# A change to a kernel

A Trainium2 kernel in raw Bass. Each change is traced through the code before it is run; then its result is given, and at the end why.

## The inputs

From the reference program:

~~~python
D_MODEL = 1024
BATCH = 1
SEQ = 256
DEPTH = 2
EPS = 1e-6
GRID_W = 64
D_MIX = D_MODEL
HEAD_DIM = 64
ATT_HEADS = (D_MIX // 2) // HEAD_DIM
ATT_KV_HEADS = 2
ATT_GROUP = ATT_HEADS // ATT_KV_HEADS
ATT_WIDTH = ATT_HEADS * HEAD_DIM
KV_WIDTH = ATT_KV_HEADS * HEAD_DIM
ATT_SCALE = HEAD_DIM ** -0.5
Q_BLOCK = 128
ROPE_THETA = 10000.0
ROPE_AXIS_DIM = HEAD_DIM // 2
HGRN_WIDTH = D_MIX // 4
HGRN_DK = 64
HGRN_DV = 64
HGRN_HEADS = HGRN_WIDTH // HGRN_DV
HGRN_CHUNK = 16
CONV_WIDTH = D_MIX - ATT_WIDTH - HGRN_WIDTH
CONV_KERNEL = 31
CONV_PAD = (CONV_KERNEL - 1) // 2
D_FF = 4 * D_MODEL
IN_COLS = ATT_WIDTH + 2 * KV_WIDTH + 5 * HGRN_WIDTH + 2 * CONV_WIDTH
N_A_LAYERS = DEPTH // 2
N_B_LAYERS = DEPTH - N_A_LAYERS
DN_ALPHA = (2.0 * DEPTH) ** 0.25
DN_BETA = (8.0 * DEPTH) ** -0.25
LN_EPS = 1e-5
HEAD_NORM_EPS = 1e-6
MIX_WIDTH = D_MODEL
MEM_LEN = 256
MEM_HEADS = 4
MEM_HEAD_DIM = D_MODEL // 16
MEM_WIDTH = MEM_HEADS * MEM_HEAD_DIM
GLA_HEADS = 4
GLA_GATE_RANK = 16
def setup_inputs(seed=0):
    out = dict(first_inputs(seed))
    for name, value in second_inputs(seed + 1).items():
        if name != "x":
            out[name + "_2"] = value
    return out
def setup_inputs(seed=0):
    import zlib
    import numpy as np
    out = dict(_drawn_inputs(seed))
    spreads = {}
    factors = {'q_norm': 5.952,
     'k_norm': 6.797,
     'conv_ln_b': 4.442,
     'a_b_gate_2': 8.0,
     'a_norm_g_2': 21.918}
    for name, (base, spread) in spreads.items():
        noise = np.random.default_rng([zlib.crc32(name.encode()), seed]).standard_normal(out[name].shape)
        drawn = base * np.exp(spread * noise) if base else spread * noise
        out[name] = jnp.asarray(drawn.astype(out[name].dtype))
    for name, factor in factors.items():
        out[name] = (out[name] * factor).astype(out[name].dtype)
    return out
~~~

## The kernel

This version passes the check below. Parts that the changes do not touch are left out, as marked.

~~~python
from contextlib import ExitStack
import numpy as np
import concourse.bass as bass
from concourse import mybir
F32 = mybir.dt.float32
BF16 = mybir.dt.bfloat16
F32R = mybir.dt.float32r
I32 = mybir.dt.int32
U32 = mybir.dt.uint32
ALU = mybir.AluOpType
ACT = mybir.ActivationFunctionType
AX = mybir.AxisListType
P = 128
TOK = 256
# ... lines 15 to 20 left out
HEAD = 64
EPS = 1e-6
LN_EPS = 1e-5
HEADS = 4
# ... lines 25 to 31 stand in the diff
GLA_H, GLA_K, GLA_V, GLA_C = 4, 96, 192, 64
MEM_H = 4
SLOT_H = 6
GROUPS = 3
# ... lines 36 to 78 left out
for _n, _w in (("ident", 128), ("iota", 128), ("zero", 128), ("blk", 128), ("ones", 128), ("rot", 128),
# ... lines 80 to 82 left out
N_CONST = _c
PAR = {}
_c = 0
for _n, _w in (("norm_mix", 8), ("norm_mlp", 8), ("qg", 1), ("kg", 1), ("ng", 2), ("cw", 62), ("cb", 2),
# ... lines 87 to 93 left out
    def mark(self, ins, s=None, n=1):
        s = self.own if s is None else s
        self.count[s.name] = self.count.get(s.name, 0) + n
        ins.then_inc(s, n)
        return self.count[s.name]
    def step(self, ins, s=None):
        s = self.own if s is None else s
        self.eng.wait_ge(s, self.mark(ins, s))
def build(nc, stream, x_in, mem_in, const_in, par_in, lb_in, par2_in, wg2_in, mask_in, lev_in, rows_in, sk_in, out):
    ctx = ExitStack()
    with ctx:
        sems = {}
        def sem(name):
            if name not in sems:
                sems[name] = ctx.enter_context(nc.semaphore(name))
            return sems[name]
# ... lines 110 to 124 left out
        CST = at("cst", [P, N_CONST])
        SMALL = at("small", [P, 112])
# ... lines 127 to 140 left out
        AC = at("ac", [P, 2 * TOK])
        EG = at("eg", [P, 2 * TOK])
        UP = at("up", [P, 2, TOK + 2 * CONV_PAD])
        W = at("w", [P, 2 * TOK])
# ... lines 145 to 150 left out
        DG = at("dg", [P, DIAGS, P])
# ... lines 152 to 171 left out
        def cst(name):
            a, b = CONST[name]
            return CST[:, a:b]
        def par(l, name, i=0, n=1):
            c = PAR[name][0] + i
            return PR[:, l, c:c + n]
# ... lines 178 to 188 left out
        both = cursor[0]
# ... lines 190 to 271 left out
        PS = [ctx.enter_context(nc.psum_tensor(f"lin{i}", [P, 512], F32)) for i in range(4)]
        M = [ctx.enter_context(nc.psum_tensor(f"m{i}", [P, 512], F32)) for i in range(4)]
        SB, TB2, OB2 = [M[0], M[1], PS[0]], [PS[2], PS[3]], [M[2], M[3]]
# ... lines 275 to 282 left out
                read_out[HP_FIRST[l] + N_IN + N_OUT + 1 + N_UP + i] = False
            for i in range(N_DENSE):
                read_out[HP_DENSE[l] + i] = False
        def reads_before(i):
# ... lines 287 to 292 stand in the diff
            sp.dma_start(X[:], x_in.rearrange("(t p) d -> p t d", p=P)).then_inc(sem("x_loaded"), 16)
            for i in range(SLOTS):
                if i == 1:
                    sp.wait_ge(sem("x_loaded"), 16)
# ... lines 297 to 308 left out
        def eight_heads_act(act, a, l, extra, between):
            def exps(n):
# ... lines 311 to 315 left out
                for qt in range(2):
                    ins = act.activation(PM[:, n % 3, qt, :], SB[n % 3][:, 256 * qt:256 * qt + 256], ACT.Exp, scale=HEAD ** -0.5,
                                         bias=SMALL[:, c + 2 + qt:c + 3 + qt], accum_out=SMALL[:, c + 4 + qt:c + 5 + qt])
                a.mark(ins, sem("exp_ready"))
            def out_(n):
                act.wait_ge(sem("pv_done"), 8 * l + n + 1)
                o = 64 * (n // 4)
                a.mark(act.activation(MIXF[o:o + 64, n % 4, :], OB2[n % 2][o:o + 64, 0:256], ACT.Copy), sem("o_ready"))
            exps(0)
            exps(1)
            for n in range(8):
# ... lines 327 to 330 left out
                a.mark(act.activation(flat(PT[:, n % 2, :, :]), TB2[n % 2][:], ACT.Copy), sem("pt_ready"))
# ... lines 332 to 339 left out
        def attention_act(act, a, g0, heads, scale, dst, part, PM=PM, PT=PT, between=lambda n: None, panel=lambda n: None):
            def tail(n):
                g = g0 + n
                act.wait_ge(sem("pt_done"), g + 1)
                a.mark(act.activation(flat(PT[:, g % 2, :, :]), M[2][:], ACT.Copy), sem("pt_ready"))
# ... lines 345 to 347 left out
                a.mark(act.activation(dst(n), M[3][o:o + 64, 0:256], ACT.Copy), sem("o_ready"))
            for n in range(heads):
# ... lines 350 to 354 left out
                for qt in range(2):
                    ins = act.activation(PM[:, g % 2, qt, :], M[g % 2][:, 256 * qt:256 * qt + 256], ACT.Exp,
                                         scale=scale, bias=SMALL[:, c + 2 + qt:c + 3 + qt], accum_out=SMALL[:, c + 4 + qt:c + 5 + qt])
# ... lines 358 to 366 left out
        def _(act):
            a = Steps(act, sem("act_step"))
            nxt = [0]
            def hi(i, it=0):
# ... lines 371 to 373 left out
                act.activation(HI[i % SLOTS][:], RAW[:, i % SLOTS, :], ACT.Copy).then_inc(hi_ready, 1)
# ... lines 375 to 378 left out
            def xh_evict(inst, gain=None):
                for kp in range(4):
                    act.wait_ge(sem("t_done"), 4 * inst + kp + 1)
                    if gain is None:
                        ins = act.activation(flat(XH[:, 2 * kp:2 * kp + 2, :]), M[kp][:], ACT.Copy)
                    else:
                        act.activation(XH[:, 2 * kp, :], M[kp][:, 0:256], ACT.Copy, scale=gain(2 * kp))
                        ins = act.activation(XH[:, 2 * kp + 1, :], M[kp][:, 256:512], ACT.Copy, scale=gain(2 * kp + 1))
                    a.mark(ins, sem("xh_ready"))
            def rstd(out_, in_, n, eps, signal=None):
                a.step(act.activation(out_, in_, ACT.Ln, scale=1.0 / n, bias=eps))
                a.step(act.activation(out_, out_, ACT.Exp, scale=-0.5), signal)
            def sigmoid(t, signal):
                a.step(act.activation(t, t, ACT.Ln, bias=1.0))
                a.mark(act.activation(t, t, ACT.Exp, scale=-1.0), signal)
# ... lines 394 to 397 left out
            act.dma_start(CST[:], const_in).then_inc(sem("cst_loaded"), 16)
# ... lines 399 to 403 left out
            def mem_evict(g):
                i = HP_MEM[g]
                act.wait_ge(hp_used, i + 1)
                act.activation(KVM[g][:], PS[i % 4][:], ACT.Copy).then_inc(bank_free[i % 4], 1)
# ... lines 408 to 410 left out
            for l in range(DEPTH):
# ... lines 412 to 422 left out
                xh_evict(2 * l, lambda k: par(l, "norm_mix", k))
                if l == 0:
                    hi_to(h0 + 3)
                else:
# ... lines 427 to 436 stand in the diff
                    rstd(flat(QK3[:])[:, 512 * j:512 * j + n], M[2][:, 0:n], HEAD, EPS, sem("qrs_ready"))
                for u in range(N_IN):
                    hi_to(h0 + u + 4)
                    i = h0 + u
                    act.wait_ge(hp_used, i + 1)
                    b = PS[i % 4]
                    if u == 4:
                        if l > 0:
                            act.wait_ge(sem("kvm_stored"), 32)
                        act.activation(QK[:, 4, :], b[:, 0:256], ACT.Copy)
                        ins = act.activation(flat(VA[:]), b[:, 256:512], ACT.Copy)
                    elif u in (2, 3, 8):
                        ins = act.activation(EG[:] if u == 8 else E[:, u - 2, :], b[:], ACT.Exp, scale=-1.0)
                    elif u in (5, 6):
                        ins = act.activation(flat(QK[:, 2 * u - 10:2 * u - 8, :]), b[:], ACT.Copy)
                    else:
                        ins = act.activation({0: flat(VR[:]), 1: Q[:], 7: AC[:], 9: GT[:]}[u], b[:], ACT.Copy)
                    ins.then_inc(bank_free[i % 4], 1)
                    if u in (2, 3, 8):
                        evicted(act, i)
                        sigmoid(EG[:] if u == 8 else E[:, u - 2, :], sem("gates_ready"))
                    if u == 5:
                        diags(0, DIAGS)
                    if u == 7:
                        qk_rstd(0)
                        qk_rstd(1)
                    if u == 8:
                        qk_rstd(2)
# ... lines 465 to 479 stand in the diff
                        rstd(XX[:, 1, 0:256], PS[1][:, 256:512], 256, EPS, sem("crs_ready"))
                    elif n == 5:
                        act.wait_ge(sem("cy_ready"), l + 1)
                        a.step(act.activation(EG[:], AC[:], ACT.Exp, scale=-1.0))
                        sigmoid(EG[:], sem("ceg_ready"))
                    elif n == 6:
                        act.wait_ge(sem("mix_ready"), l + 1)
                        a.mark(act.activation(flat(XH[:, 4:8, :]), flat(MIXF[:, 4:8, :]), ACT.Copy), sem("mixh_ready"))
                eight_heads_act(act, a, l, more_diags, conv_silu)
                a.step(act.activation(flat(XH[:, 0:4, :]), flat(MIXF[:, 0:4, :]), ACT.Copy), sem("mixh_ready"))
                if l == 0:
                    for kp in range(4):
                        act.wait_ge(sem("mt_done"), kp + 1)
                        a.mark(act.activation(flat(MEMH[:, 2 * kp:2 * kp + 2, :]), M[kp][:], ACT.Copy), sem("memh_ready"))
# ... lines 494 to 499 left out
                xh_evict(1 + 2 * l, lambda k: par(l, "norm_mlp", k))
                mem_evict(2 * l)
                hi_to(h1 + 3)
                with act.Fori(0, N_UP // 4) as it:
                    for u in range(4):
# ... lines 505 to 507 left out
                        act.activation(RB[:, u % 2, :], PS[(h1 + u) % 4][:], ACT.Relu).then_inc(bank_free[(h1 + u) % 4], 1)
# ... lines 509 to 513 left out
            for l in range(DEPTH):
# ... lines 515 to 522 left out
                if l > 0:
                    for u in range(N_SHARED):
# ... lines 525 to 527 left out
                        b = PS[i % 4]
                        if u < 3:
                            ins = act.activation(flat(KD[:, 2 * u:2 * u + 2, :]), b[:], ACT.Copy)
                        else:
                            ins = act.activation(VD[:, :, 256 * (u - 3):256 * (u - 2)], b[:].rearrange("p (t n) -> p t n", t=2), ACT.Copy)
                        ins.then_inc(bank_free[i % 4], 1)
                def mixing_panel(u):
# ... lines 535 to 537 left out
                    b = PS[i % 4]
                    if l == 0 and u >= 5:
                        t, j = (GV, u - 5) if u < 8 else (GR, u - 8)
                        ins = act.activation(t[:, :, 256 * j:256 * j + 256], b[:].rearrange("p (t n) -> p t n", t=2), ACT.Copy)
                        if u >= 8:
                            ins = act.activation(RG[:, :, 256 * j:256 * j + 256], b[:].rearrange("p (t n) -> p t n", t=2), ACT.Exp, scale=-1.0)
                    else:
                        t = (QM if u == 4 else GQ[:, 2 * u:2 * u + 2, :] if u < 2 else GK[:, 2 * u - 4:2 * u - 2, :]) if l == 0 \
                            else QM if u == 0 else QD[:, 2 * u - 2:2 * u, :]
                        ins = act.activation(flat(t[:] if t is QM else t), b[:], ACT.Copy)
                    ins.then_inc(bank_free[i % 4], 1)
                k96 = slice(0, GLA_K)
                if l == 0:
# ... lines 551 to 564 left out
                    a.step(act.activation(BL[k96], B[k96].rearrange("p h (n c) -> p (h n) c", c=GLA_C)[:, :, GLA_C - 1], ACT.Exp, scale=1.0 / 16), sem("gexp_ready"))
                    mixing_panel(5)
                    mixing_panel(6)
                    for j in range(2):
                        act.wait_ge(sem("gmask_ready"), j + 2)
                        a.mark(act.activation(AT0[:, 2 * j:2 * j + 2, P:TOK], M[j][:].rearrange("p (h q) -> p h q", h=2)[:, :, P:TOK], ACT.Copy), sem("gcross_ready"))
                    mixing_panel(7)
                    for j, bank in enumerate((3, 0, 1, 2)):
                        tt, c = j // 2, 2 * GLA_V * (j % 2)
                        act.wait_ge(sem("gval_done"), j + 1)
                        a.mark(act.activation(GO[:, tt, c:c + 2 * GLA_V], M[bank][:, 0:2 * GLA_V], ACT.Copy), sem("go_ready"))
# ... lines 576 to 589 left out
                    def turned(n):
                        act.wait_ge(sem("pt_done"), 16 + n + 1)
                        a.mark(act.activation(flat(PT2[:, n % 2, :, :]), M[2][:], ACT.Copy), sem("pt_ready"))
                    def head_out(n):
                        act.wait_ge(sem("pv_done"), 16 + n + 1)
                        o = 64 * (n % 2)
                        a.mark(act.activation(MIX2[o:o + 64, 6 + n // 2, :], M[3][o:o + 64, 0:256], ACT.Copy), sem("o_ready"))
# ... lines 597 to 626 left out
                def mix_high(a0, a1):
                    a.mark(act.activation(flat(XH[:, a0:a1, :]), flat(MIX2[:, a0:a1, :]), ACT.Copy), sem(f"mix_high{l}"))
# ... lines 629 to 639 left out
                else:
                    def slot_turned(sl):
                        act.wait_ge(sem("dpt_done"), sl + 1)
                        a.mark(act.activation(flat(PTD[:]), M[2][:], ACT.Copy), sem("dpt_ready"))
                    def slot_out(sl):
# ... lines 645 to 653 left out
                        a.mark(act.activation(MIX2[:, sl, :], M[3][:, 0:256], ACT.Copy), sem("do_ready"))
# ... lines 655 to 672 left out
                def head_scores(h):
                    act.wait_ge(sem("keysc_done"), PH * l + h + 1)
                    a.mark(act.activation(SC[:, :, 2 * h:2 * h + 2, :], M[h % 4][:].rearrange("p (t s k) -> p t s k", t=TT, s=2), ACT.Copy), sem("keysc_ready"))
# ... lines 676 to 682 left out
                for u in range(N_WQ):
# ... lines 684 to 686 left out
                    act.activation(flat(QP[:, 2 * u:2 * u + 2, :]), PS[i % 4][:], ACT.Copy).then_inc(bank_free[i % 4], 1)
# ... lines 688 to 692 left out
                def gelu(s):
# ... lines 694 to 699 left out
                    act.activation(H[:, s % AHEAD, :], PS[s % 4][:], ACT.Gelu).then_inc(sem("ge_ready"), 1)
                def act_high(s):
# ... lines 702 to 704 left out
                    act.activation(AH[s % 2][:], H[:, s % AHEAD, :], ACT.Copy).then_inc(sem("ah_ready"), 1)
                def last_hot(k):
                    t, one = UNIT * k + UNIT - 1, OB[k % HOT][:, UNIT - 1, :]
                    a.step(act.activation(one, cst("iota"), ACT.Abs, scale=-1.0, bias=PB[:, 1, t:t + 1]))
                    act.activation(one, one, ACT.Relu, scale=NPF[:, k:k + 1], bias=PF[:, t:t + 1]).then_inc(sem("oc_ready"), 1)
                def table_copy(k):
# ... lines 711 to 716 left out
                    act.activation(STG[:, g % 2, :, c:c + UNIT],
                                   M[k % 4][:].rearrange("p (t b) -> p b t", b=KEYS), ACT.Copy).then_inc(sem("table_ready"), 1)
# ... lines 719 to 723 left out
                for s in range(AHEAD):
# ... lines 725 to 735 left out
                    if 1 <= s < 5:
                        side, tt = divmod(s - 1, 2)
                        act.wait_ge(sem("tf_ready"), l + 1)
                        a.mark(act.activation(TFX[:, side, PH * tt:PH * tt + PH, :, :],
                                              TF[:, tt].rearrange("p (h s) k -> p h s k", s=2)[:, :, side, :].unsqueeze(3).to_broadcast([P, PH, TOPK, TOPK]),
                                              ACT.Copy), sem("tfx_ready"))
# ... lines 742 to 744 left out
                    if s == TABLE_AT - 2:
                        act.wait_ge(sem("selt_done"), l + 1)
                        a.mark(act.activation(flat(PB[:]), M[0][:], ACT.Copy))
                        a.step(act.activation(PF[:], M[1][:, 0:256], ACT.Copy), sem("pf_ready"))
                        a.step(act.activation(NPF[:], PF[:].rearrange("p (k t) -> p k t", t=UNIT)[:, :, UNIT - 1], ACT.Copy, scale=-1.0))
# ... lines 750 to 770 left out
        def eight_heads_dve(dve, v, l, between):
            scale = HEAD ** -0.5
            def head_max(n):
                c = 16 + 8 * (n % 4)
                dve.wait_ge(sem("sc_done"), 8 * l + n + 1)
                v.step(dve.tensor_reduce(SMALL[:, c:c + 2], SB[n % 3][:].rearrange("p (q k) -> p q k", q=2), AX.X, ALU.max))
                v.step(dve.tensor_scalar(SMALL[:, c + 2:c + 4], SMALL[:, c:c + 2], -scale, None, ALU.mult), sem("nb_ready"))
            def head_scale(n):
                c = 16 + 8 * (n % 4)
                dve.wait_ge(sem("exp_ready"), 8 * l + n + 1)
                v.step(dve.reciprocal(SMALL[:, c + 6:c + 8], SMALL[:, c + 4:c + 6]))
                for qt in range(2):
                    ins = dve.tensor_scalar(PM[:, n % 3, qt, :], PM[:, n % 3, qt, :], SMALL[:, c + 6 + qt:c + 7 + qt], None, ALU.mult)
# ... lines 784 to 794 stand in the diff
                c = 16 + 8 * (g % 2)
                dve.wait_ge(sem("sc_done"), g + 1)
                v.step(dve.tensor_reduce(SMALL[:, c:c + 2], M[g % 2][:].rearrange("p (q k) -> p q k", q=2), AX.X, ALU.max))
                v.step(dve.tensor_scalar(SMALL[:, c + 2:c + 4], SMALL[:, c:c + 2], -scale, None, ALU.mult), sem("nb_ready"))
            def head_scale(n):
                g = g0 + n
                c = 16 + 8 * (g % 2)
                dve.wait_ge(sem("exp_ready"), g + 1)
                v.step(dve.reciprocal(SMALL[:, c + 6:c + 8], SMALL[:, c + 4:c + 6]))
                for qt in range(2):
                    ins = dve.tensor_scalar(PM[:, g % 2, qt, :], PM[:, g % 2, qt, :], SMALL[:, c + 6 + qt:c + 7 + qt], None, ALU.mult)
                v.step(ins, sem("sm_ready"))
            head_max(0)
            for n in range(heads):
                if n + 1 < heads:
                    head_max(n + 1)
                head_scale(n)
                between(n)
        @block.vector
        def _(dve):
# ... lines 815 to 839 left out
            def residual(h):
                for u in range(4):
                    n, tt = divmod(u, 2)
# ... lines 843 to 846 left out
                    dve.tensor_tensor(xv, xv, PS[(h + u) % 4][:], ALU.add).then_inc(bank_free[(h + u) % 4], 1)
# ... lines 848 to 854 left out
            v.step(dve.tensor_tensor(LBS[:, 8:12], LBS[:, 0:4], LBS[:, 4:8], ALU.add))
# ... lines 856 to 858 left out
            v.step(dve.tensor_tensor(LBS[:, 4:8], LBS[:, 4:8], LBS[:, 0:4], ALU.add))
            lb4 = [LB[:, l, :, :, 0].rearrange("p a b -> p a b") for l in range(DEPTH)]
            p4 = [LBS[:, 4 * l:4 * l + 4].rearrange("p (a b) -> p a b", b=2) for l in range(DEPTH)]
            for l in range(DEPTH):
                v.step(dve.tensor_tensor(lb4[l], p4[l], p4[0], ALU.subtract))
                v.step(dve.tensor_scalar(LB[:, l, :, :, 1], lb4[l], -1.0, 1.0, ALU.mult, ALU.add))
            dve.memset(UP[:], 0.0).then_inc(sem("hid_ready"), 2)
            for l in range(DEPTH):
# ... lines 867 to 870 left out
                xl_evict(2 * l, lambda k: par(l, "norm_mix", k))
# ... lines 872 to 886 left out
                v.mark(dve.tensor_tensor(ACC[:], KS[:, 0, :], KS[:, 1, :], ALU.add), sem("ksum_ready"))
                lo_to(h0 + 7)
                def step(st):
                    dve.wait_ge(sem("hsc_done"), 2 * (STEPS * l + st + 1))
                    if st == 1:
                        dve.wait_ge(sem("lev_loaded"), 16)
                    if st >= 2:
                        dve.wait_ge(sem("hval_done"), 2 * (STEPS * l + st - 1))
                    for j in range(2):
                        sc, ss = M[j][:], SS[:, st % 2, j, :]
                        if st == 0:
                            ins = dve.tensor_tensor(ss.rearrange("p (h i) -> p h i", i=P), sc.rearrange("p (h i) -> p h i", i=P),
                                                    cst("ident").unsqueeze(1).to_broadcast([P, 4, P]), ALU.mult)
                        elif st <= LEVELS:
                            ins = dve.tensor_tensor(ss.rearrange("p (d h i) -> p d h i", d=2, i=64), sc.rearrange("p (d h i) -> p d h i", d=2, i=64),
                                                    LEV[:, st - 1, :, :].unsqueeze(2).to_broadcast([P, 2, 4, 64]), ALU.mult)
                        else:
                            ins = dve.tensor_copy(ss, sc)
                        v.mark(ins, sem("hsm_ready"))
                    if not 1 <= st <= LEVELS:
                        return
                    n = st - 1
                    m, blocks = 1 << n, 2 * TOK >> st
                    for d in range(2):
                        tot = F[:, d, :] if n == 0 else TOT[(n - 1) % 2][:, d, 0:2 * TOK >> n]
                        tot = tot.rearrange("p (b s) -> p b s", s=2)
                        dve.wait_ge(sem("qs_ready"), 2 * ((LEVELS + 1) * l + n) + d + 1)
                        if st < LEVELS:
                            v.mark(dve.tensor_tensor(TOT[n % 2][:, d, 0:blocks], tot[:, :, 0], tot[:, :, 1], ALU.mult))
                        for t, side in ((KS, d), (QS, 1 - d)):
                            x = halves(t[:, d, :], m)[:, :, side, :]
                            ins = dve.tensor_tensor(x, x, tot[:, :, 1 - side].unsqueeze(2).to_broadcast([P, blocks, m]), ALU.mult)
                        v.mark(ins, sem("qs_ready"))
# ... lines 920 to 930 left out
                if l > 0:
                    v.step(dve.memset(UP[:], 0.0))
                v.step(dve.tensor_tensor(UP[:, :, CONV_PAD:CONV_PAD + TOK], AC[:].rearrange("p (a t) -> p a t", a=2),
                                         EG[:].rearrange("p (a t) -> p a t", a=2), ALU.mult), sem("up_ready"))
                dve.wait_ge(sem("qrs_ready"), 3 * l + 3)
                v.mark(dve.scalar_tensor_tensor(out=flat(QK2[:, 0:4, :]), in0=flat(QK[:, 0:4, :]), scalar=par(l, "qg"), in1=flat(QK3[:, 0:4, :]),
                                                op0=ALU.mult, op1=ALU.mult))
                v.step(dve.scalar_tensor_tensor(out=QK2[:, 4, :], in0=QK[:, 4, :], scalar=par(l, "kg"), in1=QK3[:, 4, :],
# ... lines 939 to 942 left out
                v.mark(dve.tensor_tensor(QK3[:], QK2[:], cst("cos").unsqueeze(1).to_broadcast([P, 5, TOK]), ALU.mult))
                for j in range(3):
                    n = 2 if j < 2 else 1
                    dve.wait_ge(sem("rot_done"), 3 * l + j + 1)
                    v.step(dve.tensor_tensor(QK[:, 2 * j:2 * j + n, :], M[2][:, 0:256 * n].rearrange("p (a t) -> p a t", t=TOK),
                                             cst("sin").unsqueeze(1).to_broadcast([P, n, TOK]), ALU.mult), sem("rot_read"))
                dve.wait_ge(sem("dve_step"), v.count["dve_step"])
                v.step(dve.tensor_tensor(flat(QK[:]), flat(QK[:]), flat(QK3[:]), ALU.add), sem("qk_ready"))
# ... lines 951 to 953 left out
                def other_outputs(n):
                    if n == 1:
                        dve.wait_ge(sem("hrs_ready"), l + 1)
                        v.step(dve.tensor_tensor(SCN[:], SCN[:], GT[:], ALU.mult))
                        for ht in range(2):
                            c = slice(256 * ht, 256 * ht + 256)
                            v.step(dve.scalar_tensor_tensor(out=ACC[:, c], in0=ACC[:, c], scalar=par(l, "ng", ht), in1=TB[:, c],
# ... lines 961 to 970 stand in the diff
                            c = slice(256 * ct, 256 * ct + 256)
                            v.step(dve.scalar_tensor_tensor(out=W[:, c], in0=PS[1][:, 0:256], scalar=-1.0 / 256, in1=AC[:, c], op0=ALU.mult, op1=ALU.add))
                            v.step(dve.tensor_tensor(EG[:, c], W[:, c], W[:, c], ALU.mult), sem("csq_ready"))
                    elif n == 5:
                        dve.wait_ge(sem("crs_ready"), l + 1)
                        for ct in range(2):
                            c = slice(256 * ct, 256 * ct + 256)
                            v.step(dve.scalar_tensor_tensor(out=W[:, c], in0=W[:, c], scalar=par(l, "lng", ct), in1=XX[:, 1, 0:256],
                                                            op0=ALU.mult, op1=ALU.mult))
                            ins = dve.tensor_scalar(AC[:, c], W[:, c], par(l, "lnb", ct), None, ALU.add)
                            if ct == 0:
# ... lines 982 to 984 left out
                    elif n == 6:
                        dve.wait_ge(sem("ceg_ready"), l + 1)
                        v.step(dve.tensor_tensor(flat(MIXF[:, 6:8, :]), AC[:], EG[:], ALU.mult), sem("mix_ready"))
# ... lines 988 to 1000 left out
                xl_evict(1 + 2 * l, lambda k: par(l, "norm_mlp", k))
# ... lines 1002 to 1020 left out
            def layer_norm(n, chunks):
# ... lines 1022 to 1029 left out
                for tt in range(TT):
                    ins = dve.scalar_tensor_tensor(out=X[:, tt, :], in0=X[:, tt, :], scalar=SMALL[:, 60 + tt:61 + tt], in1=ROWS[:, 1, :],
                                                   op0=ALU.mult, op1=ALU.add)
# ... lines 1033 to 1049 left out
            for l in range(DEPTH):
# ... lines 1051 to 1053 left out
                if l == 0:
# ... lines 1055 to 1091 left out
                    def head_max(n):
                        c = 16 + 8 * (n % 2)
                        dve.wait_ge(sem("sc_done"), 16 + n + 1)
                        v.step(dve.tensor_reduce(SMALL[:, c:c + 2], M[n % 2][:].rearrange("p (q k) -> p q k", q=2), AX.X, ALU.max))
                        v.step(dve.tensor_scalar(SMALL[:, c + 2:c + 4], SMALL[:, c:c + 2], -HEAD ** -0.5, None, ALU.mult), sem("nb_ready"))
                    def head_scale(n):
                        c = 16 + 8 * (n % 2)
                        dve.wait_ge(sem("exp_ready"), 16 + n + 1)
                        v.step(dve.reciprocal(SMALL[:, c + 6:c + 8], SMALL[:, c + 4:c + 6]))
                        for qt in range(2):
                            ins = dve.tensor_scalar(PM2[:, n % 2, qt, :], PM2[:, n % 2, qt, :], SMALL[:, c + 6 + qt:c + 7 + qt], None, ALU.mult)
                        v.step(ins, sem("sm_ready"))
# ... lines 1104 to 1191 left out
                for u in range(4):
# ... lines 1193 to 1198 left out
                    dve.scalar_tensor_tensor(out=xv, in0=xv, scalar=DN_ALPHA, in1=PS[i % 4][:], op0=ALU.mult, op1=ALU.add).then_inc(bank_free[i % 4], 1)
# ... lines 1200 to 1252 left out
                v.step(dve.tensor_reduce(GSUM[:], GX[:], AX.X, ALU.add))
# ... lines 1254 to 1259 left out
                def one_hots(k):
# ... lines 1261 to 1264 left out
                    dve.tensor_tensor(oa[:], cst("iota").unsqueeze(1).to_broadcast([P, UNIT, KEYS]),
                                      PB[:, 0, t:t + UNIT].unsqueeze(2).to_broadcast([P, UNIT, KEYS]), ALU.is_equal).then_inc(sem("oa_ready"), 1)
                    for j in range(UNIT - 1):
                        ins = dve.tensor_scalar(ob[:, j, :], cst("iota"), PB[:, 1, t + j:t + j + 1], PF[:, t + j:t + j + 1], ALU.is_equal, ALU.mult)
# ... lines 1269 to 1312 left out
                for tt in range(TT):
                    for n in range(2):
                        xv = X[:, tt, 512 * n:512 * n + 512]
                        ins = dve.scalar_tensor_tensor(out=xv, in0=xv, scalar=DN_ALPHA, in1=M[2 * tt + n][:], op0=ALU.mult, op1=ALU.add)
# ... lines 1317 to 1321 left out
                v.step(ins)
                layer_norm(2 * l + 2, 2)
            v.step(dve.memset(SMALL[:, 45:46], 0.0), sem("x_final"))
        @block.gpsimd
# ... lines 1326 to 1334 stand in the diff
            pool.dma_start(memt_scr[1], turned[1]).then_inc(sem("memt_stored"), 16)
            pool.wait_ge(sem("memt_stored"), 32)
            for g in range(1, N_MEM):
# ... lines 1338 to 1343 stand in the diff
                for j in range(2):
                    pool.dma_start(turned[j], memt_scr[j]).then_inc(sem("memt_loaded"), 16)
            for l in range(DEPTH):
                d0 = HP_DENSE[l]
# ... lines 1348 to 1360 left out
        def _(pe):
            def warm(n, bank):
                for _ in range(n):
                    pe.matmul(bank[:, 0:256], cst("ident"), CST[:, 0:256], start=True, stop=True)
            def transposes(inst, src, ready, n=0, bank=M[0]):
                warm(n, bank)
                ready()
                for kp in range(4):
                    for j in range(2):
                        for tt in range(TT):
                            k = 2 * kp + j
                            ins = pe.transpose(M[kp][:, 256 * j + P * tt:256 * j + P * tt + P], src[:, tt, P * k:P * k + P], cst("ident"))
# ... lines 1373 to 1381 left out
            def half(i, modes, it=0, hh=XH, hl=XL, k0=0, first=True, last=True, between=lambda c: None, inst=None):
# ... lines 1383 to 1386 left out
                s, b = i % SLOTS, PS[i % 4]
                wh, wl = (t[s][:].rearrange("p (k n) -> p k n", k=KT) for t in (HI, LO))
                if modes == "rr":
                    for tt in range(TT):
                        if tt == 1:
                            between(0)
                        for k in range(KT):
                            operand(tt == 0, k)
                            ins = three(b[:, 256 * tt:256 * tt + 256], hh[:, k0 + k, P * tt:P * tt + P], hl[:, k0 + k, P * tt:P * tt + P],
                                        wh[:, k, :], wl[:, k, :], first and k == 0 and (last or tt == 0), last and k == KT - 1, skip_group_check=not (first and last))
                else:
                    for c, mode in enumerate(modes):
# ... lines 1399 to 1459 left out
            for l in range(DEPTH):
# ... lines 1461 to 1464 left out
                def products(st):
                    if st == 0:
                        pe.wait_ge(sem("ksum_ready"), l + 1)
                    else:
                        pe.wait_ge(sem("qs_ready"), 2 * ((LEVELS + 1) * l + st))
                        pe.wait_ge(sem("hsm_ready"), 2 * (STEPS * l + st))
                    last = [None, None]
                    for d in range(2):
                        for ht in range(2):
                            for tt in range(TT):
                                for j in range(2):
                                    o, c = slice(64 * j, 64 * j + 64), 256 * ht
                                    to = M[j][:, 256 * d + P * ht:256 * d + P * ht + P]
                                    if 1 <= st <= LEVELS:
                                        m, t = 1 << (st - 1), slice(c + P * tt, c + P * tt + P)
                                        last[j] = pe.matmul(to[:, 64 * tt:64 * tt + 64].rearrange("p (b m) -> p b m", m=m), KS[o, d, t],
                                                            halves(QS[o, d, t], m)[:, :, 1 - d, :], start=True, stop=True)
                                    elif tt == 0:
                                        key, query = c + P * d, c + P * (d if st == 0 else 1 - d)
                                        kt, qt = (ACC[o, key:key + P], Q[o, query:query + P]) if st == 0 else                                             (KS[o, d, key:key + P], QS[o, d, query:query + P])
                                        last[j] = pe.matmul(to, kt, qt, start=True, stop=True)
                    for ins in last:
                        ins.then_inc(sem("hsc_done"), 1)
                def values(st):
                    pe.wait_ge(sem("hsm_ready"), 2 * (STEPS * l + st + 1))
                    last = [None, None]
                    for d in range(2):
                        for ht in range(2):
                            for tt in range(TT):
                                for j in range(2):
                                    o, c, h = slice(64 * j, 64 * j + 64), 256 * ht, 2 * ht + j
                                    sc = SS[:, st % 2, j, 256 * d + P * ht:256 * d + P * ht + P]
                                    if 1 <= st <= LEVELS:
                                        m = 1 << (st - 1)
                                        last[j] = pe.matmul(halves(M[3][o, c + P * tt:c + P * tt + P], m)[:, :, 1 - d, :], VR[:, tt, 64 * h:64 * h + 64],
                                                            sc[:, 64 * tt:64 * tt + 64].rearrange("p (b m) -> p b m", m=m),
                                                            start=False, stop=False, skip_group_check=True)
                                    elif tt == 0:
                                        query = c + P * (d if st == 0 else 1 - d)
                                        last[j] = pe.matmul(M[3][o, query:query + P], VR[:, d, 64 * h:64 * h + 64], sc, start=(st == 0 and d == 0 and ht == 0),
                                                            stop=(st > LEVELS), skip_group_check=True)
                    for ins in last:
                        ins.then_inc(sem("hval_done"), 1)
                def over_heads(j, lhs, done):
                    n = 512 if j < 2 else 256
                    pe.matmul(M[2][:, 0:n], cst(lhs), flat(QK2[:])[:, 512 * j:512 * j + n], start=True, stop=True).then_inc(sem(done), 1)
                def recurrence(st):
# ... lines 1512 to 1514 left out
                    if st + 1 < STEPS:
                        products(st + 1)
# ... lines 1517 to 1519 left out
                        if j > 0:
                            pe.wait_ge(sem("qrs_ready"), 3 * l + j)
                        over_heads(j, "blk", "qss_done")
# ... lines 1523 to 1531 stand in the diff
                    pe.wait_ge(sem(ready), 2 * (l + 1))
                    for ct in range(2):
                        ins = pe.matmul(PS[1][:, c0:c0 + 256], cst("ones"), src[:, 256 * ct:256 * ct + 256], start=(ct == 0), stop=(ct == 1))
# ... lines 1535 to 1539 left out
                products(0)
# ... lines 1541 to 1544 left out
                pe.wait_ge(sem("up_ready"), l + 1)
                pe.wait_ge(sem("qn_ready"), l + 1)
                for j in range(3):
# ... lines 1548 to 1550 left out
                    taps(j)
                    if j == 0:
                        pe.wait_ge(sem("hsq_ready"), l + 1)
                        pe.matmul(M[3][:], cst("blk"), XX[:, 0, :], start=True, stop=True).then_inc(sem("hss_done"), 1)
# ... lines 1555 to 1562 left out
                def turn(n):
                    g = 8 * l + n
                    pe.wait_ge(sem("sm_ready"), g + 1)
                    if n >= 2:
                        pe.wait_ge(sem("pt_ready"), g - 1)
                    for kt in range(2):
# ... lines 1569 to 1580 stand in the diff
                        taps(4 + 2 * n)
                    if n + 3 < 8:
                        scores(n + 3)
                    if n < 2:
                        taps(5 + 2 * n)
                    elif n == 2:
                        over_channels("cy0_ready", AC, 0, "csum_done")
                    elif n == 3:
                        over_channels("csq_ready", EG, 256, "cvar_done")
# ... lines 1590 to 1598 left out
                for u in range(N_OUT):
                    if u == 2:
                        pe.wait_ge(sem("mixl_ready"), 2 * l + 2)
                        if l == 0:
                            pe.wait_ge(sem("memr_loaded"), 16)
                            for kp in range(4):
                                for j in range(2):
                                    for tt in range(TT):
                                        k = 2 * kp + j
                                        ins = pe.transpose(M[kp][:, 256 * j + P * tt:256 * j + P * tt + P], MEMR[:, tt, P * k:P * k + P], cst("ident"))
# ... lines 1609 to 1621 left out
            for l in range(DEPTH):
                s0 = HP_SECOND[l]
                transposes(4 + 2 * l, X, lambda: pe.wait_ge(sem("x_ready"), 2 * l + 1), 22 if l > 0 else 0, PS[3])
                warm(5, PS[3])
# ... lines 1626 to 1940 left out
def layout_first(inp):
# ... lines 1942 to 1953 left out
    par = np.concatenate([
# ... lines 1955 to 2005 left out
def kernel(**inputs):
    import concourse.bacc as _bacc
    from concourse.bass_utils import run_bass_kernel_spmd
    parts, par, lb = layout_first(inputs)
# ... lines 2010 to 2021 left out
~~~

## The check

Each version is built for the chip and then run in the instruction-level simulator with its race detector on. The run must end, and the outputs must be finite and agree with the reference within bounds. A version can fail by a data race, a semaphore race, a deadlock, NaN or inf, wrong values, a read of memory that it has not written, or a refusal by the build. The simulator fills memory that was never written with NaN and refuses most reads of bytes that still belong to an earlier tile. The race detector takes semaphore waits and drains, with what follows from them, as order. Queue order serves between TensorE's matmuls and transposes, except in the row-tile case below; on another engine it does not order a compute instruction's write after an earlier compute instruction's read, whatever the distance. It also counts as data races, when nothing orders them, two engines on one PSUM bank and 32-partition quadrant, reads included; two matmuls from different row tiles of one tiling mode into one bank and quadrant; and two Pool instructions in which different Q7 cores both read or both write the same 16 partitions, the cores being counted from each operand's start partition. A wait on an engine's compute instruction covers its earlier compute instructions. Most reads of SBUF or PSUM bytes last written under another tensor's name are refused, padding included.

## Change 1, to the kernel above

~~~diff
--- before.py
+++ after.py
@@ -25,7 +25,7 @@
 LEVELS = 7
 STEPS = LEVELS + 2
 DIAGS = 12
-TAPS_AT = [6, 6, 8, 6] + [9] * 4
+TAPS_AT = [4, 4, 5, 4, 4, 4, 3, 3]
 CONV_K = 31
 CONV_PAD = 15
 D_FF = 4096
@@ -287,6 +287,8 @@
             return sum(read_out[j] for j in range(i % 4, i, 4))
         def evicted(eng, i, it=0):
             eng.wait_ge(bank_free[i % 4], reads_before(i) + 1 + it)
+        def tap_product(i):
+            return (EG, AC)[i % 4 // 2][:, 256 * (i % 2):256 * (i % 2) + 256]
         block = ctx.enter_context(nc.Block())
         @block.sync
         def _(sp):
@@ -427,10 +429,16 @@
                     mem_evict(1)
                 def diags(n0, n1):
                     for n in range(n0, n1):
-                        m = 2 * CONV_K * l + n
+                        m = CONV_K * l + n
                         if n >= DIAGS:
                             act.wait_ge(sem("diag_used"), m - DIAGS + 1)
                         a.mark(act.activation(DG[:, n % DIAGS, :], cst("ident"), ACT.Copy, scale=par(l, "cw", n)), sem("diag_ready"))
+                def products(n0, n1):
+                    act.wait_ge(sem("up_ready"), l + 1)
+                    for i in range(n0, n1):
+                        if i >= 4:
+                            act.wait_ge(sem("tap_added"), CONV_K * l + i - 3)
+                        a.mark(act.activation(tap_product(i), UP[:, 1, i:i + TOK], ACT.Copy, scale=par(l, "cw", CONV_K + i)), sem("tap_made"))
                 def qk_rstd(j):
                     n = 512 if j < 2 else 256
                     act.wait_ge(sem("qss_done"), 3 * l + j + 1)
@@ -465,15 +473,21 @@
                 evicted(act, h0 + 9)
                 hi_to(h0 + N_IN + N_OUT)
                 taps = [sum(TAPS_AT[:k]) for k in range(len(TAPS_AT) + 1)]
-                diags(DIAGS, taps[3])
+                products(0, 4)
+                diags(DIAGS, taps[4])
+                products(4, 8)
                 a.step(act.activation(SCN[:], GT[:], ACT.Exp, scale=-1.0))
                 sigmoid(SCN[:], sem("scn_ready"))
-                diags(taps[3], taps[4])
+                products(8, 12)
                 act.wait_ge(sem("hss_done"), l + 1)
                 rstd(TB[:], M[3][:], HEAD, EPS, sem("hrs_ready"))
                 def more_diags(n):
                     if n < 2:
-                        diags(taps[4 + 2 * n], taps[6 + 2 * n])
+                        for i in range(taps[4 + 2 * n], taps[6 + 2 * n]):
+                            diags(i, i + 1)
+                            p = 12 + 8 * n + i - taps[4 + 2 * n]
+                            products(p, p + 1)
+                        products(p + 1, 20 if n == 0 else CONV_K)
                 def conv_silu(n):
                     if n == 4:
                         act.wait_ge(sem("cvar_done"), l + 1)
@@ -784,11 +798,14 @@
                 v.step(ins, sem("sm_ready"))
             head_max(0)
             head_max(1)
+            head_scale(0)
+            head_max(2)
             for n in range(8):
-                head_scale(n)
-                if n + 2 < 8:
-                    head_max(n + 2)
+                if n + 1 < 8:
+                    head_scale(n + 1)
                 between(n)
+                if n + 3 < 8:
+                    head_max(n + 3)
         def attention_dve(dve, v, g0, heads, scale, PM=PM, between=lambda n: None):
             def head_max(n):
                 g = g0 + n
@@ -961,10 +978,11 @@
                                                             op0=ALU.mult, op1=ALU.mult))
                         v.step(dve.tensor_tensor(flat(MIXF[:, 4:6, :]), ACC[:], SCN[:], ALU.mult))
                     elif n == 2:
-                        dve.wait_ge(sem("diag_used"), 2 * CONV_K * (l + 1))
-                        for ct in range(2):
+                        dve.wait_ge(sem("diag_used"), CONV_K * (l + 1))
+                        dve.wait_ge(sem("tap_added"), CONV_K * (l + 1))
+                        for ct, sums in enumerate((PS[1][:, 0:256], W[:, 256:512])):
                             c = slice(256 * ct, 256 * ct + 256)
-                            v.step(dve.tensor_scalar(AC[:, c], PS[1][:, c], par(l, "cb", ct), None, ALU.add), sem("cy0_ready"))
+                            v.step(dve.tensor_scalar(AC[:, c], sums, par(l, "cb", ct), None, ALU.add), sem("cy0_ready"))
                     elif n == 3:
                         dve.wait_ge(sem("csum_done"), l + 1)
                         for ct in range(2):
@@ -1326,9 +1344,21 @@
         def _(pool):
             pool.wait_ge(sem("x_loaded"), 16)
             pool.dma_start(LEV[:], lev_in).then_inc(sem("lev_loaded"), 16)
+            def add_products(l):
+                sums = W[:, 256:512]
+                for i in range(CONV_K):
+                    n = CONV_K * l + i
+                    pool.wait_ge(sem("tap_made"), n + 1)
+                    if i == 0:
+                        ins = pool.tensor_copy(sums, tap_product(i))
+                    else:
+                        pool.wait_ge(sem("tap_added"), n)
+                        ins = pool.tensor_tensor(sums, sums, tap_product(i), ALU.add)
+                    ins.then_inc(sem("tap_added"), 1)
             pool.wait_ge(sem("hval_done"), 2 * STEPS)
             pool.dma_start(MEMR[:], mem_in.rearrange("(t p) d -> p t d", p=P)).then_inc(sem("memr_loaded"), 16)
             turned = [t[:].rearrange("p k t -> p (k t)") for t in (MEMH, MEML)]
+            add_products(0)
             pool.wait_ge(sem("memh_ready"), 4)
             pool.dma_start(memt_scr[0], turned[0]).then_inc(sem("memt_stored"), 16)
             pool.wait_ge(sem("meml_ready"), 4)
@@ -1338,6 +1368,7 @@
                 if g == 1:
                     pool.wait_ge(hp_used, HP_MEM[1] - 4)
                 elif g == 2:
+                    add_products(1)
                     pool.wait_ge(sem("mixl_ready"), 3)
                 else:
                     pool.wait_ge(sem("gon_ready"), 4)
@@ -1523,9 +1554,8 @@
                 done = [0]
                 def taps(k):
                     for n in range(done[0], done[0] + TAPS_AT[k]):
-                        ct, i = divmod(n, CONV_K)
-                        pe.wait_ge(sem("diag_ready"), 2 * CONV_K * l + n + 1)
-                        pe.matmul(PS[1][:, 256 * ct:256 * ct + 256], DG[:, n % DIAGS, :], UP[:, ct, i:i + TOK], start=(i == 0), stop=(i == CONV_K - 1))\
+                        pe.wait_ge(sem("diag_ready"), CONV_K * l + n + 1)
+                        pe.matmul(PS[1][:, 0:256], DG[:, n % DIAGS, :], UP[:, 0, n:n + TOK], start=(n == 0), stop=(n == CONV_K - 1))\
                           .then_inc(sem("diag_used"), 1)
                     done[0] += TAPS_AT[k]
                 def over_channels(ready, src, c0, done):
@@ -1569,12 +1599,18 @@
                         for qt in range(2):
                             ins = pe.transpose(TB2[n % 2][:, 256 * kt + P * qt:256 * kt + P * qt + P], PM[:, n % 3, qt, P * kt:P * kt + P], cst("ident"))
                     ins.then_inc(sem("pt_done"), 1)
+                def keep_warm(n):
+                    for _ in range(n):
+                        pe.matmul(PS[1][:, 256:512], cst("ident"), CST[:, 0:256], start=False, stop=False, skip_group_check=True)
                 for n in range(3):
                     scores(n)
                 taps(3)
+                keep_warm(8)
                 turn(0)
                 for n in range(8):
                     g, o = 8 * l + n, 64 * (n // 4)
+                    if n == 1:
+                        keep_warm(6)
                     if n + 1 < 8:
                         turn(n + 1)
                     if n < 2:
~~~

### Trace

1. The hunks in order.
 - `TAPS_AT` becomes `[4, 4, 5, 4, 4, 4, 3, 3]`.
 - `tap_product(i)` names four 256-column slots in EG and AC.
 - ACT: `diags` counts `CONV_K` per layer; new `products` writes the slots from UP and increments `tap_made`.
 - ACT: calls to `products` are spread between the diagonals, and `more_diags` interleaves both.
 - DVE: the order of `head_max` and `head_scale` changes.
 - DVE at n == 2: waits on `diag_used` and `tap_added`, then reads PS[1][:, 0:256] and W[:, 256:512].
 - Pool: `add_products(l)` sums into W[:, 256:512], called after the MEMR load and again at g == 2.
 - PE: taps handle channel tile 0 only; `keep_warm` writes PS[1][:, 256:512].

2. Do the counts close? The prefix sums are 0, 4, 8, 13, 17, 21, 25, 28, 31, so eight calls issue 31 taps. ACT makes 0..11 at u == 5, then 12..16, then 17..24 and 25..30 in `more_diags`: 31 diagonals. PE waits `CONV_K * l + n + 1` and DVE waits `CONV_K * (l + 1)`, both at 31 per layer. Diagonal 12 waits `diag_used` ≥ 1 in layer 0 and ≥ 32 in layer 1, the first tap of its own layer. Diagonals 0..11 of layer 1 reuse slots whose taps DVE waited for in layer 0 before the later work could proceed. The counts agree.

3. Product indices: 0..3, 4..7 and 8..11 come before the heads. In `more_diags(0)`, i = 17..24 gives p = 12..19, and `products(20, 20)` makes nothing. In `more_diags(1)`, i = 25..30 gives p = 20..25, then `products(26, 31)`. Total 31, each once and in order. The scale is `par(l, "cw", CONV_K + i)`, the old column for ct = 1. The last read is UP[:, 1, 30:286], and UP holds 256 + 30 = 286 columns.

4. Are the slots reused safely? Slots by i % 4 are EG low, EG high, AC low, AC high. Product 4 waits `tap_added` ≥ 1, product 17 ≥ 14, product 30 ≥ 27: in each case the addition of product i - 4. In layer 1 product 4 waits 32, the first addition of that layer. Products 0..3 wait `up_ready` ≥ l + 1, which sits on the DVE multiply that reads AC and EG. That also orders UP and its earlier zeroed padding before ACT's read. Layer 1's memset of UP follows DVE's wait on `tap_added` 31 of layer 0, so ACT's reads are over.

5. Pool: i = 0 copies after `tap_made` ≥ 1; i = 15 waits `tap_made` 16 and `tap_added` 15; i = 30 waits 31 and 30. Each read-modify-write of W thus waits for the previous one to complete, which the Trainium skill's GPSIMD page asks for only where different cores are involved. Every operand is SBUF at partition 0, so no PSUM reaches Pool. Each of the two semaphores has one incrementing engine, and every threshold is met by a definite increment.

6. Could W still be in use when Pool copies? In layer 1 the chain is DVE's earlier W work, `up_ready`, ACT, `tap_made`, Pool. The same chain holds for any DVE use before `up_ready` in layer 0. The printed uses of W after that begin at n == 2, behind `tap_added`. DVE lines 920-930 and 951-953 are left out; nothing printed uses W there. The n == 3 write of W follows the n == 2 read by a `v.step`.

7. DVE's n == 2 write of AC: Pool's reads have ended by `tap_added`, and ACT's writes precede those through `tap_made`. EG is overwritten at n == 3, later still. Pool's second operand is therefore never overwritten early.

8. PSUM: `keep_warm` uses start=False in PS[1]. Tap 0 has start=True in that bank and precedes it on PE. The Trainium skill's PSUM page says this clears the bits of the whole 2 KiB bank, so the first warm matmul overwrites columns 256:512 and the other 13 accumulate finite constants. Does this disturb the open tap sum? Its columns 0:256 are disjoint and nothing clears bits meanwhile. Columns 256:512 are next written by `over_channels("csq_ready", EG, 256, ...)` with a start on its first matmul. `skip_group_check=True` is given, as in the recurrence.

9. Does a warm matmul collide with DVE's read of PS[1]? The last six are issued at n == 1 before `turn(2)`, and taps 25..30 follow. PE completes matmuls in order, so `diag_used` = 31 covers them. The next PE writes to PS[1] wait both `cy0_ready` increments. No overlap remains.

10. New head order on DVE: max 0, max 1, scale 0, max 2; then n = 0: scale 1, between 0, max 3; n = 2: scale 3, between 2, max 5; n = 4: scale 5, between 4, max 7; n = 7: only between 7. `nb_ready` and `sm_ready` still rise in head order. SMALL has four slots: max 3 takes the fourth, and max 4 reuses head 0's after scale 0. PM is scaled in place on slot n % 3, as before; scale 2 still waits exp 2.

11. Is there a cycle? between(2) now precedes max 5, and it needs all taps and additions.
 - Taps 25..30 run in PE's n == 1, after `turn(2)`, which needs scale 2 from DVE iteration 1.
 - Their diagonals need `diag_used` up to 19, met by taps(4) at PE n == 0.
 - Max 4 needs scores(4), which follows taps(6); its diagonals come from ACT's second `more_diags`. Max 3, which feeds exps(3), is issued in iteration 0 and needs only scores(3) from PE n == 0.
 - At PE n == 2, `turn(3)` needs scale 3, issued before between(2); the csum product then waits between(2). At n == 3, csq waits between(3), after scale 4, whose exp depends on max 4.
 - between(5) waits `crs_ready`, from conv_silu(4) after PE n == 3; between(6) waits conv_silu(5), after between(5).
 No loop shows. ACT lines 327-339 are left out, so the exact place of the callbacks is not fixed.

12. Can ACT stall earlier? `products(0, 4)` waits `up_ready` ahead of SCN. The old `diags(DIAGS, taps[3])` already needed taps, which PE issues after its own `up_ready` wait, so that dependency is old. Products 4..7 need Pool past `hval_done` 18, and PE finishes the recurrence on evictions ACT has already made. In layer 1 Pool first passes g == 1, whose `hp_used` wait precedes mem item 1, evicted before layer 1's inputs. In layer 0 `memh_ready` is waited only after the additions. So before the additions Pool is not waiting on the heads that need it.

13. Operands: ACT Copy with a per-partition scale already serves `diags`. Pool's copy and add are fp32 over 128 partitions. The fp32 sum of 31 products equals the old tap sum apart from rounding.

14. Forecast: every printed count, slot and wait closes. The riskiest new access is Pool's sum in W[:, 256:512] with its slots in EG and AC. DVE's wait `tap_added` ≥ `CONV_K * (l + 1)` and ACT's wait at i - 3 close it. What remains is hidden uses of W and the omitted ACT loop lines. A pass is expected.

Verdict before the run: it passes the check (chance of passing: 77 in 100).

### Result

The version passed the check. It also gave the right result on a Trainium2 chip.

## Why change 1 passed

A near version failed with a data race:

~~~text
PsumBankConflict: PSUM bank conflict (core 0): DVE READ(lin1) and the earlier PE WRITE(lin1) both use PSUM bank 1, partitions 0-31, and nothing orders them: the earlier instruction is PE instruction #871 and engine DVE is only synchronized with PE instructions through #863.
Prior Instruction I-9413 :  PE Matmult out=[dt.float32@lin1_set+256:[[512, 128], [1, 256]]] in=[dt.float32@cst_60_set:[[1344, 128], [1, 256]], dt.float32@cst_60_set:[[1344, 128], [1, 128]]] start_tensor_calc=False stop_tensor_calc=False tile_size=(128, 128) tile_position=(0, 0) 
[cut]
~~~

From that version to this one:

~~~diff
--- before.py
+++ after.py
@@ -1610,5 +1610,5 @@
                 for n in range(8):
                     g, o = 8 * l + n, 64 * (n // 4)
-                    if n in (1, 2):
+                    if n == 1:
                         keep_warm(6)
                     if n + 1 < 8:
~~~

The easiest place to break was PSUM bank `PS[1]`. It holds the open tap sum in columns 0:256, the `keep_warm` scratch in 256:512, and is read by DVE at n == 2.

DVE waits for `diag_used` ≥ `CONV_K * (l + 1)`. TensorE matmuls complete in program order (the Trainium skill's TensorE page), so that wait covers every matmul before tap 30. With `if n == 1:`, the six warm matmuls precede `turn(2)` and taps 25..30, so they are covered. The next PE write to the bank waits for both `cy0_ready` increments.

The near version had `if n in (1, 2):`. Its n == 2 set follows the last tap, so nothing orders it with the DVE read. The message names that writer by shape: `lin1_set+256`, 256 columns, `start_tensor_calc=False`, operands from `cst`. DVE was synchronized through PE #863, likely tap 30; #871 is likely among the six late matmuls. The reader is likely `PS[1][:, 0:256]` at n == 2, since the printed part does not identify it.

The columns differ, but the checker's rule and the skill's PSUM page both count bank and quadrant. The near version on a chip: not run.

The trace in hindsight. The forecast was right. Step 9 decided it: the last six warm matmuls stand before taps 25..30, so `diag_used` 31 covers them. The near run shows this order is needed.

One false wording, in step 11: "between(2) now precedes max 5". It did so before as well, since the old n = 2 ran max 4 then between(2), and max 5 came at n = 3. What moved ahead of between(2) is scale 3. The conclusion stands.

Steps 6, 11 and 12 rested partly on left-out lines: other uses of W, the ACT callback places, and the recurrence and `hp_used` order. The pass shows that these bring no failure in the simulator; the chip run gave the right result too.

To carry over. When matmuls are added to a PSUM bank that another engine reads, check that they stand before the PE instruction whose semaphore that reader waits for, or are held back until the read is done, even where their columns differ.
